# A change to a kernel

A Trainium2 kernel in raw Bass. Each change is traced through the code before it is run; then its result is given, and at the end why.

## The inputs

From the reference program:

~~~python
D_MODEL = 1024
BATCH = 1
SEQ = 256
DEPTH = 1
CONV_CH = 512
CONV_WIDTH = 31
N_HEADS = 8
HEAD_DIM = 64
ATTN_W = N_HEADS * HEAD_DIM
MOBA_BLOCK = 256
MOBA_TOPK = 3
Q_CHUNK = 128
N_EXPERTS = 32
TOP_K = 4
D_FF = D_MODEL
SWIGLU_LIMIT = 7.0
SWIGLU_ALPHA = 1.702
MOE_ROWS = 256
N_IN = 2 * CONV_CH + 3 * ATTN_W + 2 * D_MODEL
EPS = 1e-6
kernel_name = "hybrid_conformer_moba_moe_block"
_drawn_inputs = setup_inputs
def setup_inputs(seed: int = 0) -> dict:
    key = jax.random.key(seed)
    ks = jax.random.split(key, 20)
    L, D, C, A, E, F = DEPTH, D_MODEL, CONV_CH, ATTN_W, N_EXPERTS, D_FF
    n = jax.random.normal
    f32 = jnp.float32
    return {
        "x": n(ks[0], (BATCH, SEQ, D), f32),
        "norm1_g": 1.0 + 0.01 * n(ks[1], (L, D), f32),
        "w_in": n(ks[2], (L, D, N_IN), f32) * D ** -0.5,
        "b_gates": 0.01 * n(ks[3], (L, 2 * D), f32),
        "conv_dw": n(ks[4], (L, CONV_WIDTH, C), f32) * CONV_WIDTH ** -0.5,
        "conv_dw_b": 0.01 * n(ks[5], (L, C), f32),
        "conv_ln_g": 1.0 + 0.01 * n(ks[6], (L, C), f32),
        "conv_ln_b": 0.01 * n(ks[7], (L, C), f32),
        "w_conv_out": n(ks[8], (L, C, D), f32) * C ** -0.5,
        "q_norm_g": 1.0 + 0.01 * n(ks[9], (L, HEAD_DIM), f32),
        "k_norm_g": 1.0 + 0.01 * n(ks[10], (L, HEAD_DIM), f32),
        "w_attn_out": n(ks[11], (L, A, D), f32) * A ** -0.5,
        "w_out": n(ks[12], (L, D, D), f32) * D ** -0.5,
        "norm2_g": 1.0 + 0.01 * n(ks[13], (L, D), f32),
        "w_router": n(ks[14], (L, D, E), f32) * D ** -0.5,
        "b_router": 0.01 * n(ks[15], (L, E), f32),
        "w_up_gate": n(ks[16], (L, E, D, 2 * F), f32) * D ** -0.5,
        "b_up_gate": 0.01 * n(ks[17], (L, E, 2 * F), f32),
        "w_down": n(ks[18], (L, E, F, D), f32) * F ** -0.5,
        "b_down": 0.01 * n(ks[19], (L, E, D), f32),
    }
def setup_inputs(seed=0):
    import zlib
    import numpy as np
    out = dict(_drawn_inputs(seed))
    spreads = {}
    factors = {'norm1_g': 2.987,
     'b_gates': 8.0,
     'conv_dw_b': 8.72,
     'conv_ln_g': 68.217,
     'conv_ln_b': 76.35,
     'q_norm_g': 22.674,
     'k_norm_g': 8.0,
     'b_router': 10.332,
     'b_up_gate': 25.768,
     'b_down': 95.153,
     'norm2_g': 12.052}
    for name, (base, spread) in spreads.items():
        noise = np.random.default_rng([zlib.crc32(name.encode()), seed]).standard_normal(out[name].shape)
        drawn = base * np.exp(spread * noise) if base else spread * noise
        out[name] = __import__('jax').numpy.asarray(drawn.astype(out[name].dtype))
    for name, factor in factors.items():
        out[name] = (out[name] * factor).astype(out[name].dtype)
    return out
~~~

## The kernel

This version passes the check below. Parts that the changes do not touch are left out, as marked.

~~~python
import concourse.bass as bass
from concourse import mybir
from contextlib import ExitStack
F32 = mybir.dt.float32
F32R = mybir.dt.float32r
I32 = mybir.dt.int32
U32 = mybir.dt.uint32
ALU = mybir.AluOpType
ACT = mybir.ActivationFunctionType
AX = mybir.AxisListType
P = 128
T = 256
MT = T // P
D = 1024
KD = D // P
# ... lines 16 to 20 left out
E = 32
TOPK = 4
# ... lines 23 to 26 left out
SLOTS = 32
REP = P // SLOTS
WIDE = 64
MAX_TILES = T // SLOTS
ITEMS = TOPK * T // SLOTS + E
T_FIRST, T_EXPERT, T_TILE, T_ORDER = 0, E + 1, E + 1 + ITEMS, E + 1 + 2 * ITEMS
T_LEAD = T_ORDER + E
TABLE = T_LEAD + 1
# ... lines 35 to 41 left out
LARGEST = 3e38
def hybrid_block(nc, x, norm1_g, w_in, b_gates, conv_dw, conv_dw_b, conv_ln_g, conv_ln_b, w_conv_out,
# ... lines 44 to 46 left out
    with ctx:
        def sb(name, shape, dt=F32):
            return ctx.enter_context(nc.sbuf_tensor(name, shape, dt))
# ... lines 50 to 62 left out
        REG_H = sb("reg_h", [P, 2048])
        REG_M = sb("reg_m", [P, 1280])
        REG_R = sb("reg_r", [P, 1152])
# ... lines 66 to 96 left out
        hx = REG_H[:, :].rearrange("p (m d) -> p m d", m=MT)
        uT = REG_U.rearrange("p (k t) -> p k t", k=KD)
        mixT = uT
        u2T = uT
        def features(m):
            return hx[:, m, :].rearrange("t (f k) -> t k f", k=KD)
        rows = REG_R[0:30, 512:640]
# ... lines 104 to 111 stand in the diff
        actT = REG_R[:, 896:1152].rearrange("p (r s) -> p r s", r=KD)
        XT = REG_R[:, 0:KD * SLOTS].rearrange("p (k s) -> p k s", k=KD)
        hot = REG_R[:, 512:512 + MT * SLOTS].rearrange("p (m s) -> p m s", m=MT)
        hotg = REG_R[:, 640:896].rearrange("p (m s) -> p m s", m=MT)
        outs = UP_EVEN[:, 0:2048].rearrange("p (m d) -> p m d", m=MT)
        bdown = REG_M[0:2 * E, 768:1280]
        gT = sb("gates_t", [2 * E, T])
        wr = REG_M[:, 0:KD * E].rearrange("p (k e) -> p k e", k=KD)
# ... lines 120 to 126 stand in the diff
        dwT = REG_M[:, 256:256 + KC * TAPS].rearrange("p (c w) -> p c w", c=KC)
        epst = sb("epst", [P, 1])
        st = sb("st", [P, 24])
        ssqk = sb("ssqk", [P, 2 * MT * HEADS])
        rqk = sb("rqk", [P, 2 * MT * HEADS])
        steep = sb("steep", [P, MT * HEADS])
        mx = sb("mx", [P, 2, 2])
        nmx = sb("nmx", [P, 2, 2])
# ... lines 135 to 144 stand in the diff
        pos = sb("pos", [P, MT, E])
        steps_over = REG_M[0:E, 548:548 + MAX_TILES]
        wide = REG_M[0:E, 556:556 + 1]
        key = REG_M[0:E, 557:557 + 4]
        turn = REG_M[0:E, 561:561 + 1]
        before = REG_M[0:E, 562:562 + E]
        at_turn = REG_M[0:E, 594:594 + E + 1]
        exp_col = REG_M[0:E, 630:630 + 3]
        by_turn = REG_M[0:E, 627:627 + 2]
        later = REG_M[0:E, 629:629 + 1]
        cum = sb("cum", [1, TABLE], I32)
        pick = sb("pick", [P, E])
# ... lines 157 to 159 left out
        bup = sb("bup", [P, 512])
        sel = sb("sel", [P, P])
        ys = sb("ys", [P, 2, 512], F32R)
        hotT = sb("hotT", [P, MT, P], F32R)
        bgc = par[:, 0:16]
        dwb, lng, lnb = par[:, 16:20], par[:, 20:24], par[:, 24:28]
        qg, kg = par[:, 28:29], par[:, 29:30]
        bank = [ctx.enter_context(nc.psum_tensor(f"bank{i}", [P, 512], F32)) for i in range(8)]
        UP, ROWS, GA, YB = bank[0:4]
        GT = ROWS[2 * E:4 * E, T:2 * T]
        def up_columns(a, k, q):
# ... lines 171 to 176 stand in the diff
            return [sem(n) for n in names.split()]
        par_in, g1_in, small_in, bup_in, bdown_in, out_sem = sems("par_in g1_in small_in bup_in bdown_in out_sem")
        x_in = [sem(f"x_in{m}") for m in range(MT)]
        half_in = [[sem(f"half_in{s}_{b}") for b in range(2)] for s in range(2)]
        first_half_used = sem("first_half_used")
# ... lines 182 to 187 left out
        pool_const, expert_const = sems("pool_const expert_const")
        act_step, dve_step, pool_step = sems("act_step dve_step pool_step")
        bank_full = [sem(f"bank_full{i}") for i in range(4)]
        bank_free = [sem(f"bank_free{i}") for i in range(4)]
        ssx, rstd_ready, rstd_row, u_ready, par_full, par_ready = sems("ssx rstd_ready rstd_row u_ready par_full par_ready")
        w_hi_ready, w_lo_ready, u_hi_ready, u_lo_ready = sems("w_hi_ready w_lo_ready u_hi_ready u_lo_ready")
        mix_hi, mix_lo, cv_hi, cv_lo, o_hi = sems("mix_hi mix_lo cv_hi cv_lo o_hi")
        q_copied, qk_std, rqk_ready, qk_scaled, qkT_full, qkT_ready = sems("q_copied qk_std rqk_ready qk_scaled qkT_full qkT_ready")
        s_full, nmx_ready, exp_done, rsm_ready = sems("s_full nmx_ready exp_done rsm_ready")
        p_scaled, t_full, t_read, pv_done, o_read = sems("p_scaled t_full t_read pv_done o_read")
        a_ready, cv_done, csum_ready, norm_ready, cT_ready = sems("a_ready cv_done csum_ready norm_ready cT_ready")
# ... lines 199 to 205 stand in the diff
        up_done = [sem(f"up_done{c}") for c in range(UPS)]
        down_left = sem("down_left")
        down_done = [sem(f"down_done{c}") for c in range(DOWNS)]
        clip_ready, lin_ready, sigm_ready, act_ready, actT_ready = sems("clip_ready lin_ready sigm_ready act_ready actT_ready")
        y_high, y_ready, moe_step = sems("y_high y_ready moe_step")
        out_first, out_second = sems("out_first out_second")
# ... lines 212 to 243 left out
        U_OUT = U_CONV + 4
        U_U2T = U_OUT + 4
        U_LOG = U_U2T + 4
        U_TAB = U_LOG + 1
# ... lines 248 to 255 left out
        def full(eng, u):
            eng.wait_ge(bank_full[u % 4], u // 4 + 1)
        def freed(eng, u):
            eng.wait_ge(bank_free[u % 4], u // 4 + 1)
# ... lines 260 to 273 left out
        def _(sp):
# ... lines 275 to 303 left out
            for r, src in ((28, q_norm_g), (29, k_norm_g)):
                sp.dma_start(rows[r:r + 1, :].rearrange("r (h d) -> r h d", h=2),
                             src.rearrange("(r h d) -> r h d", r=1, h=1).to_broadcast([1, 2, HD])).then_inc(par_in, 16)
# ... lines 307 to 312 left out
            for i in range(3, CONV_W):
                for b in range(2):
                    load_half(i, b)
                if i == 5:
                    for q in range(4):
                        sp.dma_start(bup[q * E:(q + 1) * E, :].rearrange("e (g f) -> e g f", g=2),
                                     b_up_gate.rearrange("e (g h f) -> e g h f", g=2, h=4)[:, :, q, :]).then_inc(bup_in, 16)
# ... lines 320 to 339 left out
                load_down(0, b, 1 + b, 0)
            half_used(sp, OUT_W + 1, 0)
            load_up_rows(0, 0, 1, 0)
            load_down(0, 2, 3, 0)
            used(sp, OUT_W + 1)
# ... lines 345 to 351 stand in the diff
            def items_before(t):
                return sp.value_load(cum[0:1, bass.ds(t + T_FIRST, 1)], min_val=1, max_val=ITEMS - 1)
            def fetch_up(a, e, items):
                n = UPK * 2 * FF
                for c in range(UPS):
                    sp.wait_ge(up_done[c], items)
                    sp.dma_start(up_part(a, c, n), w_up_gate[bass.ds(e, 1), :, :].rearrange("e (p k) n -> p (e k n)", k=KD)[:, n * c:n * c + n]
                                 ).then_inc(up_in[a][c], 16)
            def fetch_up_sooner(a, e, items):
                n = 2 * FF
                for first, end, c, done in ((0, 1, 0, up_row[0]), (1, 2, 0, up_row[1]), (2, 4, 0, up_done[0]),
                                            (4, 6, 1, up_done[1]), (6, 8, 1, up_done[1])):
                    sp.wait_ge(done, items)
# ... lines 365 to 396 left out
            sp.wait_ge(lead_ready, 1)
# ... lines 398 to 402 left out
            sp.wait_ge(cum_ready, 1)
# ... lines 404 to 414 left out
        def _(pool):
            nc.gpsimd.memset(ones[:], 1.0).then_inc(pool_step, 1)
            nc.gpsimd.memset(epst[:], EPS).then_inc(pool_step, 1)
            pool.wait_ge(pool_step, 2)
            nc.gpsimd.affine_select(out=ident[:], in_=ones[:], compare_op=ALU.is_equal, fill=0.0,
# ... lines 420 to 426 stand in the diff
            nc.gpsimd.iota(dist[:, P:3 * P], [[-1, T]], base=P, channel_multiplier=1,
                           allow_small_or_imprecise_dtypes=True).then_inc(pool_step, 1)
            pool.wait_ge(pool_step, 4)
            nc.gpsimd.affine_select(out=dist[:, 0:P], in_=dist[:, 0:P], compare_op=ALU.is_ge, fill=FAR,
                                    base=0, pattern=[[-1, P]], channel_multiplier=1).then_inc(pool_const, 1)
            nc.gpsimd.affine_select(out=dist[:, P:3 * P], in_=dist[:, P:3 * P], compare_op=ALU.is_ge, fill=FAR,
                                    base=P, pattern=[[-1, T]], channel_multiplier=1).then_inc(pool_const, 1)
            nc.gpsimd.memset(hp, 0.0).then_inc(pool_const, 1)
            for h in range(HEADS):
                nc.gpsimd.memset(steep[:].rearrange("p (m h) -> p m h", m=MT)[:, :, h:h + 1], -2.0 ** (8.0 * (h + 1) / HEADS)).then_inc(slopes_set, 1)
            nc.gpsimd.iota(exp_col[:, 1:2], [[0, 1]], base=0, channel_multiplier=1,
                           allow_small_or_imprecise_dtypes=True).then_inc(expert_const, 1)
            nc.gpsimd.iota(exp_col[:, 2:3], [[0, 1]], base=0, channel_multiplier=-1,
                           allow_small_or_imprecise_dtypes=True).then_inc(expert_const, 1)
            pool.wait_ge(expert_const, 2)
            nc.gpsimd.tensor_scalar(later[:], exp_col[:, 1:2], 2.0, None, ALU.is_ge).then_inc(expert_const, 1)
            nc.gpsimd.memset(steps_over[:], 1.0).then_inc(expert_const, 1)
            nc.gpsimd.memset(quarter_of[:], 0.0).then_inc(pool_step, 1)
            pool.wait_ge(pool_step, 5)
            for q in range(4):
                pool.wait_ge(pool_const, 6 + 2 * q)
                nc.gpsimd.tensor_copy(pick[q * E:(q + 1) * E, :], ident[0:E, 0:E]).then_inc(pool_const, 1)
# ... lines 449 to 458 stand in the diff
            def step(ins):
                steps[0] += 1
                ins.then_inc(act_step, 1)
                act.wait_ge(act_step, steps[0])
            act.dma_start(g1c[:], norm1_g.rearrange("(p k) -> p k", k=KD)).then_inc(g1_in, 16)
            for r, src, n in ((16, conv_dw_b, 4), (20, conv_ln_g, 4), (24, conv_ln_b, 4)):
                act.dma_start(rows[r:r + n, :], src.rearrange("(r c) -> r c", c=P)).then_inc(par_in, 16)
            act.dma_start(g2c[:], norm2_g.rearrange("(p k) -> p k", k=KD)).then_inc(par_in, 16)
            act.wait_ge(pool_const, 1)
# ... lines 468 to 471 left out
            nc.scalar.activation(st[:, 2:4], st[:, 0:2], ACT.Sqrt, bias=epst[:], scale=1.0 / D).then_inc(ssx, 1)
            act.dma_start(brt[:], b_router.partition_broadcast(P)).then_inc(small_in, 16)
            act.dma_start(wr[:], w_router.rearrange("(p k) n -> p k n", k=KD)).then_inc(small_in, 16)
# ... lines 475 to 492 left out
            nc.scalar.activation(aT[:, 2:4, :], bank[(U_G + 1) % 4][:].rearrange("p (a b) -> p a b", a=2),
                                 ACT.Identity).then_inc(bank_free[(U_G + 1) % 4], 1)
            for b in range(2):
                weights_high(2, b)
            for b in range(2):
                u = U_G + 2 + b
                full(act, u)
                nc.scalar.activation(sq[:, 2 * b:2 * b + 2, :], bank[u % 4][:].rearrange("p (a b) -> p a b", a=2),
                                     ACT.Sigmoid).then_inc(bank_free[u % 4], 1)
            for b in range(2):
                weights_high(3, b)
            for i, t in enumerate((qn, kn)):
                for m in range(MT):
# ... lines 506 to 513 left out
                    ins.then_inc(bank_free[u % 4], 1)
                    freed(act, u)
                    weights_high(4 + i, m)
            nc.scalar.activation(rqk[:], ssqk[:], ACT.Sqrt, bias=epst[:], scale=1.0 / HD).then_inc(qk_std, 1)
# ... lines 518 to 529 left out
            for i in range(16):
# ... lines 531 to 538 left out
                if 0 <= h < HEADS:
                    act.wait_ge(nmx_ready, 2 * h + 2)
                    s = sc[h % 3]
                    nc.scalar.activation(s[:, 0:P], s[:, 0:P], ACT.Exp, bias=nmx[:, h % 2, 0:1], scale=-1.0,
                                         accum_out=sm[:, h % 2, 0:1]).then_inc(exp_done, 1)
                    nc.scalar.activation(s[:, P:3 * P], s[:, P:3 * P], ACT.Exp, bias=nmx[:, h % 2, 1:2], scale=-1.0,
                                         accum_out=sm[:, h % 2, 1:2]).then_inc(exp_done, 1)
# ... lines 546 to 559 left out
                if 0 <= c < KC and not odd:
                    act.wait_ge(pv_done, 2 * c + 2)
                    nc.scalar.activation(ao_r[0][:, c, :], O_BANK[:, 0:T], ACT.Identity).then_inc(o_hi, 1)
# ... lines 563 to 577 left out
            nc.scalar.activation(st[:, 8:10], VAR_BANK[:, 0:MT], ACT.Sqrt, bias=epst[:], scale=1.0 / CC).then_inc(conv_std, 1)
            for c in range(KC):
                if c % 2 == 0:
                    act.wait_ge(norm_ready, c // 2 + 1)
                nc.scalar.activation(cv[:, c, :], xc[:, c, :], ACT.Silu, bias=lnb[:, c:c + 1], scale=lng[:, c:c + 1]).then_inc(cT_ready, 1)
# ... lines 583 to 598 left out
            for m in range(MT):
                freed(act, U_OUT + m)
                step(nc.scalar.activation(junk2[:, 0:512], hx[:, m, 0:512], ACT.Square, accum_out=st[:, 22 + m:23 + m]))
            step(nc.scalar.activation(st[:, 20:22], st[:, 22:24], ACT.Identity, bias=epst[:], scale=1.0 / D))
            for m in range(MT):
                freed(act, U_OUT + 2 + m)
                step(nc.scalar.activation(junk2[:, 512:1024], hx[:, m, 512:1024], ACT.Square, accum_out=st[:, 12 + m:13 + m]))
                nc.scalar.activation(st[:, 14 + m:15 + m], st[:, 12 + m:13 + m], ACT.Sqrt, bias=st[:, 20 + m:21 + m], scale=1.0 / D).then_inc(std2, 1)
# ... lines 607 to 615 stand in the diff
            for half in range(2):
                act.dma_start(bdown[half * E:(half + 1) * E, :], b_down[:, 512 * half:512 * half + 512]).then_inc(bdown_in, 16)
            items = act.value_load(cum[0:1, E:E + 1], min_val=1, max_val=ITEMS - 1)
            with act.Fori(0, items) as n:
                act.wait_ge(clip_ready, n + 1)
                nc.scalar.activation(ACT_B, ACT_A, ACT.Sigmoid, scale=ALPHA).then_inc(sigm_ready, 1)
                act.wait_ge(hotT_ready, n + 2)
                act.wait_ge(scattered, n + 1)
                for half, done in enumerate((down_left, down_done[DOWNS - 1])):
                    act.wait_ge(done, n + 1)
                    r = slice(half * 64, half * 64 + 64)
                    nc.scalar.activation(ys[0:64, half, :], YB[r, :], ACT.Identity, scale=gslot[r, :]).then_inc(y_high, 1)
            for half, done in enumerate((scattered_left, scattered)):
                act.wait_ge(done, items + 1)
                nc.scalar.activation(outs[:, 0, 512 * half:512 * half + 512], acc[half][:], ACT.Identity).then_inc(out_first, 1)
# ... lines 631 to 633 left out
        def _(dve):
            steps = [0]
            def done(ins):
                steps[0] += 1
                ins.then_inc(dve_step, 1)
                return steps[0]
            def step(ins):
                dve.wait_ge(dve_step, done(ins))
            nc.vector.memset(ys[:].bitcast(F32), 0.0).then_inc(y_ready, 2)
            nc.vector.memset(hotT[:].bitcast(F32), 0.0).then_inc(hotT_ready, 1)
            dve.wait_ge(g1_in, 16)
            for b in range(4):
# ... lines 646 to 649 left out
                ins.then_inc(bank_free[u % 4], 1)
                if b == 0:
                    dve.wait_ge(ssx, 1)
                    nc.vector.reciprocal(st[:, 4:6], st[:, 2:4]).then_inc(rstd_ready, 1)
# ... lines 654 to 656 left out
            for half in range(2):
                ks = slice(4 * half, 4 * half + 4)
                nc.vector.tensor_tensor(uT[:, ks, :], xg[:, ks, :], RSTD_BANK[:, 0:T].unsqueeze(1).to_broadcast([P, 4, T]),
                                        ALU.mult).then_inc(u_ready, 1)
# ... lines 661 to 672 left out
            nc.vector.tensor_tensor(aT[:, 0:2, :], bank[U_G % 4][:].rearrange("p (a b) -> p a b", a=2),
                                    rstd_c.unsqueeze(1).to_broadcast([P, 2, T]), ALU.mult).then_inc(bank_free[U_G % 4], 1)
# ... lines 675 to 780 left out
            nc.vector.reciprocal(st[:, 10:12], st[:, 8:10]).then_inc(conv_rstd, 1)
            dve.wait_ge(rstd_full, 1)
            for b in range(2):
                nc.vector.tensor_tensor(conv_half(xc, b), conv_half(xc, b), VAR_BANK[:, T:2 * T].unsqueeze(1).to_broadcast([P, 2, T]),
                                        ALU.mult).then_inc(norm_ready, 1)
            weights_low(CONV_W, 0)
            def att_mix(b):
                u = U_ATT + b
                full(dve, u)
                nc.vector.tensor_tensor(mixT[:, 2 * b:2 * b + 2, :], bank[u % 4][:].rearrange("p (a b) -> p a b", a=2),
                                        gates[:, 8 + 2 * b:10 + 2 * b, :], ALU.mult).then_inc(bank_free[u % 4], 1)
# ... lines 792 to 801 left out
            def mix_add(b):
# ... lines 803 to 806 left out
                nc.vector.tensor_tensor(prod, bank[u % 4][:].rearrange("p (a b) -> p a b", a=2),
                                        gates[:, 2 * b:2 * b + 2, :], ALU.mult).then_inc(bank_free[u % 4], 1)
                freed(dve, u)
                freed(dve, U_ATT + b)
                nc.vector.tensor_tensor(mixT[:, 2 * b:2 * b + 2, :], mixT[:, 2 * b:2 * b + 2, :], prod, ALU.add).then_inc(mix_ready, 1)
# ... lines 812 to 823 left out
            mix_low(3)
            for b in range(2):
                weights_low(OUT_W + 1, b)
            def add_to_h(n, m):
                u = U_OUT + 2 * n + m
# ... lines 829 to 848 stand in the diff
            def build_rest(slot, e):
                for m in range(MT):
                    nc.vector.tensor_scalar(hotg[:, m, :].rearrange("p (r s) -> p r s", r=REP),
                                            slot.unsqueeze(1).to_broadcast([P, REP, SLOTS]),
                                            pos[:, m, e], None, ALU.is_equal).then_inc(rest_built, 1)
# ... lines 854 to 905 stand in the diff
                nc.vector.transpose(XT, rows[:, 0:256].rearrange("p (f k) -> p k f", k=KD)).then_inc(rows_turned, 1)
# ... lines 907 to 924 stand in the diff
            done(nc.vector.tensor_copy(cum[0:1, T_EXPERT:T_EXPERT + ITEMS], ib[0:1, 64:64 + ITEMS]))
            step(nc.vector.tensor_tensor(trow, iota[0:1, 0:ITEMS], ib[0:1, 128:128 + ITEMS], ALU.subtract))
            nc.vector.tensor_scalar(cum[0:1, T_TILE:T_TILE + ITEMS], trow, MAX_TILES - 1.0, None, ALU.min).then_inc(cum_ready, 1)
            def expert_of(n):
# ... lines 929 to 936 stand in the diff
                build_rest(slot_of(n), bass.ds(expert_of(n), 1))
                following = expert_of(n + 1)
                build_hot(slot_of(n + 1), bass.ds(following, 1))
                dve.wait_ge(up_done[0], n + 1)
                build_sel(bass.ds(following, 1))
                dve.wait_ge(up_done[UPS - 1], n + 1)
                nc.vector.tensor_scalar(ACT_A, UP[:, 0:256], LIMIT, None, ALU.min).then_inc(clip_ready, 1)
                nc.vector.tensor_scalar(ACT_C, UP[:, 256:512], LIMIT, -LIMIT, ALU.min, ALU.max).then_inc(lin_ready, 1)
                dve.wait_ge(lin_ready, n + 1)
                dve.wait_ge(clip_ready, n + 1)
                nc.vector.scalar_tensor_tensor(ACT_C, ACT_C, 1.0, ACT_A, ALU.add, ALU.mult).then_inc(moe_step, 1)
                dve.wait_ge(moe_step, 2 * n + 1)
                dve.wait_ge(sigm_ready, n + 1)
                nc.vector.tensor_tensor(ACT_A, ACT_C, ACT_B, ALU.mult).then_inc(act_ready, 1)
# ... lines 951 to 953 left out
                nc.vector.tensor_copy(hotT[:], GA[:, 0:T].rearrange("p (m t) -> p m t", m=MT)).then_inc(moe_step, 1)
                nc.vector.tensor_copy(gslot[:], GA[:, T:T + 1]).then_inc(hotT_ready, 1)
                rows_turn(n + 1, ROWS)
                rows_scale(n + 1)
                dve.wait_ge(y_ready, 2 * n + 2)
                for half in range(2):
                    r = slice(half * 64, half * 64 + 64)
                    dve.wait_ge(y_high, 2 * n + half + 1)
                    nc.vector.scalar_tensor_tensor(ys[64:P, half, :], YB[r, :], gslot[0:64, :], ys[0:64, half, :].bitcast(F32),
                                                   ALU.mult, ALU.subtract).then_inc(y_ready, 1)
            for half, done in enumerate((scattered_left, scattered)):
                dve.wait_ge(done, items + 1)
                nc.vector.tensor_copy(outs[:, 1, 512 * half:512 * half + 512], acc[2 + half][:]).then_inc(out_second, 1)
        @block.tensor
        def _(pe):
# ... lines 969 to 976 left out
            pe.wait_ge(pool_const, 1)
            for m in range(MT):
                pe.wait_ge(x_in[m], 16)
                for b in range(4):
# ... lines 981 to 983 left out
                    if m == MT - 1:
                        ins.then_inc(bank_full[(U_XT + b) % 4], 1)
# ... lines 986 to 1135 left out
            def branch(i, base, src, b, before=None, after=None):
# ... lines 1137 to 1141 left out
                for c in range(2):
# ... lines 1143 to 1145 left out
                    if c == 1:
                        ins.then_inc(bank_full[u % 4], 1)
                    elif after:
                        after()
            def conv_mean():
                pe.wait_ge(nmx_ready, 2 * HEADS)
                pe.wait_ge(csum_ready, 1)
                mm(MEAN_BANK[:, 0:T], ones[:], csum, start=True, stop=True).then_inc(mean_full, 1)
# ... lines 1154 to 1177 left out
            def transpose_h(m):
                freed(pe, U_OUT + m)
                freed(pe, U_OUT + 2 + m)
                for b in range(2):
                    u = U_U2T + 2 * m + b
                    claim(u)
                    for j in range(4):
# ... lines 1185 to 1196 stand in the diff
            split(OUT_W + 1, 1)
            out_product(OUT_W + 1, 0, 4, 8)
            out_product(OUT_W + 1, 1, 4, 6)
# ... lines 1200 to 1215 stand in the diff
                        ins = mm(o[q * SLOTS:(q + 1) * SLOTS, 0:256], hot[:, m, :], hx[:, m, 256 * q:256 * q + 256],
                                 start=(m == 0), stop=(m == MT - 1))
                ins.then_inc(gathered, 1)
            pe.wait_ge(tab_ready, 1)
            claim(U_TAB)
# ... lines 1221 to 1243 stand in the diff
            mm(o[0:E, 0:1], at_turn[:, 0:E], exp_col[:, 0:1], start=True, stop=True)
            mm(o[0:E, 1:2], at_turn[:, 0:E], exp_col[:, 2:3], start=True, stop=False)
            mm(o[0:E, 1:2], at_turn[:, 1:E + 1], exp_col[:, 1:2], start=False, stop=True)
            mm(o[0:1, 64:64 + E], exp_col[:, 1:2], at_turn[:, 0:E], start=True, stop=True).then_inc(bank_full[U_TURN % 4], 1)
            def gates_turned(m):
# ... lines 1249 to 1255 stand in the diff
            tiles, jump = by_turn[:, 0:1], by_turn[:, 1:2]
            mm(bank[U_ENDS % 4][0:E, 0:1], tri[0:E, 0:E], tiles, start=True, stop=False)
            mm(bank[U_ENDS % 4][0:E, 0:1], ident[0:E, 0:E], tiles, start=False, stop=True).then_inc(bank_full[U_ENDS % 4], 1)
            gates_turned(1).then_inc(gt_full, 1)
            pe.wait_ge(order_ready, 1)
# ... lines 1261 to 1264 left out
            mm(ib[0:1, 128:128 + ITEMS], tiles, past, start=True, stop=True).then_inc(bank_full[U_ITEMS % 4], 1)
            def scatter(n):
                for half, done in enumerate((scattered_left, scattered)):
                    pe.wait_ge(y_ready, 2 * n + 1 + half)
                    for m in range(MT):
                        ins = mm(acc[2 * m + half][:], hotT[:, m, :], ys[:, half, :], start=False, stop=False, skip_group_check=True)
                    ins.then_inc(done, 1)
# ... lines 1272 to 1277 left out
            def tile(n, a, pair, first=False, last=False):
# ... lines 1279 to 1291 left out
                pe.wait_ge(hotT_ready, n + 1)
# ... lines 1293 to 1297 left out
                mm(GA[:, T:T + 1], hotg[:, 1, :], gcur[:, 1:2], start=False, stop=True).then_inc(hotT_full, 1)
                pe.wait_ge(hot_built, MT * n + 2 * MT)
# ... lines 1300 to 1323 left out
            def tiles_of(e, a, pair, last=False):
                first = pe.value_load(cum[0:1, bass.ds(e, 1)], min_val=0, max_val=ITEMS - 1)
                end = pe.value_load(cum[0:1, bass.ds(e + 1, 1)], min_val=1, max_val=ITEMS - 1)
                with pe.Fori(first, end) as n:
                    tile(n, a, pair, last=last)
            end = pe.alloc_register("first_end")
            with pe.Fori(0, end) as n:
                tile(n, 0, 0, first=True)
# ... lines 1332 to 1337 stand in the diff
                    r = slice(half * E, half * E + E)
                    mm(acc[2 * m + half][:], gT[r, m * P:(m + 1) * P], bdown[r, :], start=False, stop=False, skip_group_check=True)
            with pe.Fori(1, E // 2 - 1) as pair:
                for a in range(2):
                    tiles_of(pe.snap(2 * pair + a), a, pair)
# ... lines 1343 to 1345 left out
            pe.wait_ge(hotT_ready, items + 1)
# ... lines 1347 to 1365 left out
~~~

## The check

Each version is built for the chip and then run in the instruction-level simulator with its race detector on. The run must end, and the outputs must be finite and agree with the reference within bounds. A version can fail by a data race, a semaphore race, a deadlock, NaN or inf, wrong values, a read of memory that it has not written, or a refusal by the build. The simulator fills memory that was never written with NaN and refuses most reads of bytes that still belong to an earlier tile. The race detector takes semaphore waits and drains, with what follows from them, as order. Queue order serves between TensorE's matmuls and transposes, except in the row-tile case below; on another engine it does not order a compute instruction's write after an earlier compute instruction's read, whatever the distance. It also counts as data races, when nothing orders them, two engines on one PSUM bank and 32-partition quadrant, reads included; two matmuls from different row tiles of one tiling mode into one bank and quadrant; and two Pool instructions in which different Q7 cores both read or both write the same 16 partitions, the cores being counted from each operand's start partition. A wait on an engine's compute instruction covers its earlier compute instructions. Most reads of SBUF or PSUM bytes last written under another tensor's name are refused, padding included.

## Change 1, to the kernel above

~~~diff
--- before.py
+++ after.py
@@ -104,8 +104,6 @@
         dwr = REG_R[0:TAPS, 0:512]
         sc = [REG_R[:, 384 * i:384 * i + 384] for i in range(3)]
         junk2 = REG_R[:, 0:1024]
-        eq = REG_R[:, 512:768].rearrange("p (m j e) -> p m j e", m=MT, j=TOPK)
-        eqg = REG_R[:, 768:1024].rearrange("p (m j e) -> p m j e", m=MT, j=TOPK)
         trow = REG_R[0:1, 1088:1088 + ITEMS]
         past = REG_R[0:E, 1024:1024 + ITEMS]
         ACT_A, ACT_B, ACT_C = [REG_M[:, 256 * i:256 * i + 256] for i in range(3)]
@@ -120,7 +118,7 @@
         ident = sb("ident", [P, P])
         tri = REG_M[:, 768:768 + P]
         ones = REG_M[:, 896:896 + P]
-        iota = sb("iota", [P, T])
+        iota = sb("iota", [P, T + 1])
         par = sb("par", [P, 30])
         g1c = sb("g1c", [P, KD])
         g2c = sb("g2c", [P, KD])
@@ -135,10 +133,11 @@
         sm = sb("sm", [P, 2, 2])
         rsm = sb("rsm", [P, 2, 2])
         brt = REG_M[:, 516:516 + E]
-        lg = REG_M[:, 380:380 + MT * E].rearrange("p (m e) -> p m e", m=MT)
-        top = REG_M[:, 633:633 + 16].rearrange("p (m j) -> p m j", m=MT)
-        topi = sb("topi", [P, MT, 8], U32)
-        topf = REG_M[:, 649:649 + 16].rearrange("p (m j) -> p m j", m=MT)
+        lg = REG_M[:, 256:256 + MT * (E + 4)].rearrange("p (m e) -> p m e", m=MT)
+        kept = REG_M[:, 665:665 + MT * (E + 4)].rearrange("p (m e) -> p m e", m=MT)
+        ev = REG_M[:, 380:380 + MT * E].rearrange("p (m e) -> p m e", m=MT)
+        parts = REG_R[:, 0:MT * P].rearrange("p (m t) -> p m t", m=MT)
+        top = REG_M[:, 633:633 + 16 * MT].rearrange("p (m a j) -> p m a j", m=MT, a=2)
         gt4 = REG_M[:, 444:444 + MT * TOPK].rearrange("p (m j) -> p m j", m=MT)
         gate = sb("gate", [P, MT, E])
         msk = REG_M[:, 452:452 + MT * E].rearrange("p (m e) -> p m e", m=MT)
@@ -171,6 +170,8 @@
             return up[a][:, k, :].rearrange("p (g f) -> p g f", g=2)[:, :, 256 * q:256 * q + 256]
         S_BANKS, T_BANK, O_BANK = bank[4:6], bank[6], bank[7]
         PAR_BANK, RSTD_BANK = bank[4:6]
+        PARTS = bank[6:8]
+        COUNTS = UP[0:E, 2 * E:2 * E + 1]
         MEAN_BANK, VAR_BANK = bank[4:6]
         acc = bank[4:8]
         def sems(names):
@@ -199,7 +200,8 @@
         slopes_set, mean_full, var_full, conv_std, conv_rstd, rstd_full = sems("slopes_set mean_full var_full conv_std conv_rstd rstd_full")
         gates_ready, mix_ready, out_half = sems("gates_ready mix_ready out_half")
         std2, rstd2, v0_ready, expg, tab_ready = sems("std2 rstd2 v0_ready expg tab_ready")
-        eqg_ready, gate_ready, wide_ready, cum_ready = sems("eqg_ready gate_ready wide_ready cum_ready")
+        parts_full, parts_copied, logits_second, counts_full, counts_read = sems("parts_full parts_copied logits_second counts_full counts_read")
+        gate_ready, wide_ready, cum_ready = sems("gate_ready wide_ready cum_ready")
         gt_full, gt_copied, turn_copied, lead_ready, order_ready = sems("gt_full gt_copied turn_copied lead_ready order_ready")
         hot_built, rest_built, sel_ready, gathered, rows_turned = sems("hot_built rest_built sel_ready gathered rows_turned")
         xt_ready, scattered_left, scattered, hotT_full, hotT_ready = sems("xt_ready scattered_left scattered hotT_full hotT_ready")
@@ -345,7 +347,7 @@
             load_up_rows(0, 1, 2, 0)
             load_up(0, 2, 0)
             load_down(0, 3, 4, 0)
-            full(sp, U_LOG)
+            sp.wait_ge(parts_full, MT)
             load_down(1, 0, 1, 1)
             def expert_of(t):
                 return sp.value_load(cum[0:1, bass.ds(t + T_ORDER, 1)], min_val=0, max_val=E - 1)
@@ -420,7 +422,7 @@
                                     base=0, pattern=[[-1, P]], channel_multiplier=1).then_inc(pool_const, 1)
             nc.gpsimd.affine_select(out=tri[:], in_=ones[:], compare_op=ALU.is_gt, fill=0.0,
                                     base=0, pattern=[[1, P]], channel_multiplier=-1).then_inc(pool_const, 1)
-            nc.gpsimd.iota(iota[:], [[1, T]], base=0, channel_multiplier=0,
+            nc.gpsimd.iota(iota[:], [[1, T + 1]], base=0, channel_multiplier=0,
                            allow_small_or_imprecise_dtypes=True).then_inc(pool_const, 1)
             nc.gpsimd.iota(dist[:, 0:P], [[-1, P]], base=0, channel_multiplier=1,
                            allow_small_or_imprecise_dtypes=True).then_inc(pool_step, 1)
@@ -449,10 +451,6 @@
                 pool.wait_ge(pool_const, 7 + 2 * q)
                 nc.gpsimd.memset(quarter_of[q * E:(q + 1) * E, q * SLOTS:(q + 1) * SLOTS], 1.0).then_inc(pool_const, 1)
             pool.wait_ge(pool_const, 14)
-            pool.wait_ge(eqg_ready, 1)
-            nc.gpsimd.tensor_tensor(eqg[:, :, 0:2, :], eqg[:, :, 0:2, :], eqg[:, :, 2:4, :], ALU.add).then_inc(pool_step, 1)
-            pool.wait_ge(pool_step, 6)
-            nc.gpsimd.tensor_tensor(gate[:], eqg[:, :, 0, :], eqg[:, :, 1, :], ALU.add).then_inc(gate_ready, 1)
         @block.scalar
         def _(act):
             steps = [0]
@@ -607,9 +605,10 @@
             nc.scalar.activation(mx[:, 0, 0:1], epst[:], ACT.Exp)
             act.wait_ge(v0_ready, 1)
             for m in range(MT):
-                ins = nc.scalar.activation(gt4[:, m, :], top[:, m, 0:TOPK], ACT.Exp, bias=st[:, 16 + m:17 + m],
-                                           accum_out=st[:, 18 + m:19 + m])
-            ins.then_inc(expg, 1)
+                nc.scalar.activation(gt4[:, m, :], top[:, m, 0, 0:TOPK], ACT.Exp, bias=st[:, 16 + m:17 + m],
+                                     accum_out=st[:, 18 + m:19 + m]).then_inc(expg, 1)
+            for m in range(MT):
+                nc.scalar.activation(ev[:, m, :], lg[:, m, 0:E], ACT.Exp, bias=st[:, 16 + m:17 + m]).then_inc(expg, 1)
             act.wait_ge(gt_full, 1)
             nc.scalar.activation(gT[:], GT, ACT.Identity).then_inc(gt_copied, 1)
             act.wait_ge(cum_ready, 1)
@@ -829,20 +828,6 @@
                 full(dve, u)
                 hs = hx[:, m, n * 512:(n + 1) * 512]
                 nc.vector.tensor_tensor(hs, hs, bank[u % 4][:], ALU.add).then_inc(bank_free[u % 4], 1)
-            for m in range(MT):
-                add_to_h(0, m)
-            for m in range(MT):
-                add_to_h(1, m)
-                for b in range(2):
-                    u = U_U2T + 2 * m + b
-                    full(dve, u)
-                    nc.vector.tensor_tensor(u2T[:, 4 * b:4 * b + 4, m * P:(m + 1) * P],
-                                            bank[u % 4][:].rearrange("p (a b) -> p a b", a=4),
-                                            g2c[:, 4 * b:4 * b + 4].unsqueeze(2).to_broadcast([P, 4, P]),
-                                            ALU.mult).then_inc(bank_free[u % 4], 1)
-            dve.wait_ge(std2, MT)
-            nc.vector.reciprocal(st[:, 6:8], st[:, 14:16]).then_inc(rstd2, 1)
-            dve.wait_ge(rstd2, 1)
             def build_hot(slot, e):
                 for m in range(MT):
                     nc.vector.tensor_scalar(hot[:, m, :], slot, pos[:, m, e], st[:, 6 + m:7 + m], ALU.is_equal, ALU.mult).then_inc(hot_built, 1)
@@ -854,52 +839,70 @@
                     nc.vector.tensor_scalar(gcur[:, m:m + 1], gate[:, m, e], 1.0, None, ALU.mult).then_inc(rest_built, 1)
             def build_sel(e):
                 nc.vector.tensor_scalar(sel[:], quarter_of[:], pick[:, e], None, ALU.mult).then_inc(sel_ready, 1)
+            done(nc.vector.memset(lg[:, :, E:E + 4], -LARGEST))
+            done(nc.vector.memset(top[:, :, 1, 0:4], -LARGEST))
             dve.wait_ge(pool_const, 14)
             build_sel(slice(0, 1))
+            for m in range(MT):
+                add_to_h(0, m)
+            def copy_parts(m):
+                dve.wait_ge(parts_full, m + 1)
+                nc.vector.tensor_copy(parts[:, m, :], PARTS[m][:, 0:P]).then_inc(parts_copied, 1)
+            for m in range(MT):
+                add_to_h(1, m)
+                if m == 1:
+                    copy_parts(0)
+                for b in range(2):
+                    u = U_U2T + 2 * m + b
+                    full(dve, u)
+                    nc.vector.tensor_tensor(u2T[:, 4 * b:4 * b + 4, m * P:(m + 1) * P],
+                                            bank[u % 4][:].rearrange("p (a b) -> p a b", a=4),
+                                            g2c[:, 4 * b:4 * b + 4].unsqueeze(2).to_broadcast([P, 4, P]),
+                                            ALU.mult).then_inc(bank_free[u % 4], 1)
+            dve.wait_ge(std2, MT)
+            nc.vector.reciprocal(st[:, 6:8], st[:, 14:16]).then_inc(rstd2, 1)
+            dve.wait_ge(rstd2, 1)
+            dve.wait_ge(small_in, 32)
+            def biased(m, logits):
+                return nc.vector.scalar_tensor_tensor(lg[:, m, 0:E], logits, st[:, 6 + m:7 + m], brt[:], ALU.mult, ALU.add)
+            def choose(m):
+                step(nc.vector.max(top[:, m, 0, :], lg[:, m, 0:E]))
+                step(nc.vector.match_replace(kept[:, m, :], top[:, m, :, 0:4], lg[:, m, :], LARGEST))
+                nc.vector.tensor_tensor(msk[:, m, :], kept[:, m, 0:E], lg[:, m, 0:E], ALU.not_equal).then_inc(tab_ready, 1)
             full(dve, U_LOG)
-            dve.wait_ge(small_in, 32)
-            for m in range(MT):
-                ins = nc.vector.scalar_tensor_tensor(lg[:, m, :], bank[U_LOG % 4][:, m * E:(m + 1) * E], st[:, 6 + m:7 + m],
-                                                     brt[:], ALU.mult, ALU.add)
-            ins.then_inc(bank_free[U_LOG % 4], 1)
+            biased(0, bank[U_LOG % 4][:, 0:E]).then_inc(bank_free[U_LOG % 4], 1)
+            copy_parts(1)
             freed(dve, U_LOG)
-            for m in range(MT):
-                last = done(nc.vector.max(top[:, m, :], lg[:, m, :]))
-            dve.wait_ge(dve_step, last)
-            nc.vector.tensor_scalar(st[:, 16:18], top[:, :, 0], -1.0, None, ALU.mult).then_inc(v0_ready, 1)
-            for m in range(MT):
-                last = done(nc.vector.max_index(topi[:, m, :], top[:, m, :], lg[:, m, :]))
-            dve.wait_ge(dve_step, last)
-            step(nc.vector.tensor_copy(topf[:], topi[:]))
-            full_shape = [P, MT, TOPK, E]
-            step(nc.vector.tensor_tensor(eq, iota[:, 0:E].unsqueeze(1).unsqueeze(1).to_broadcast(full_shape),
-                                         topf[:, :, 0:TOPK].unsqueeze(3).to_broadcast(full_shape), ALU.is_equal))
-            nc.vector.tensor_reduce(msk[:], eq.rearrange("p m j e -> p m e j"), AX.X, ALU.add).then_inc(tab_ready, 1)
-            dve.wait_ge(expg, 1)
-            step(nc.vector.reciprocal(st[:, 18:20], st[:, 18:20]))
-            step(nc.vector.tensor_tensor(gt4[:], gt4[:], st[:, 18:20].unsqueeze(2).to_broadcast([P, MT, TOPK]), ALU.mult))
-            nc.vector.tensor_tensor(eqg, eq, gt4[:].unsqueeze(3).to_broadcast(full_shape), ALU.mult).then_inc(eqg_ready, 1)
+            choose(0)
+            dve.wait_ge(logits_second, 1)
+            step(biased(1, UP[:, 0:E]))
+            choose(1)
+            nc.vector.tensor_scalar(st[:, 16:18], top[:, :, 0, 0], -1.0, None, ALU.mult).then_inc(v0_ready, 1)
+            dve.wait_ge(counts_full, 1)
+            dve.wait_ge(expert_const, 4)
+            nc.vector.tensor_scalar(wide[:], COUNTS, float(WIDE), later[:], ALU.is_gt, ALU.mult).then_inc(wide_ready, 1)
+            slot_starts = iota[0:E, 0:T].rearrange("e (k s) -> e k s", s=SLOTS)[:, 1:MAX_TILES, 0]
+            nc.vector.tensor_scalar(steps_over[:, 1:MAX_TILES], slot_starts, COUNTS, None, ALU.is_lt).then_inc(counts_read, 1)
+            dve.wait_ge(counts_read, 1)
+            step(nc.vector.tensor_reduce(exp_col[:, 0:1], steps_over[:], AX.X, ALU.add))
             full(dve, U_TAB)
             tb = bank[U_TAB % 4]
-            cn = tb[0:E, 2 * E:2 * E + 1]
-            dve.wait_ge(expert_const, 4)
-            nc.vector.tensor_scalar(wide[:], cn, float(WIDE), later[:], ALU.is_gt, ALU.mult).then_inc(wide_ready, 1)
-            dve.wait_ge(tab_ready, 1)
-            step(nc.vector.scalar_tensor_tensor(pos[:], tb[:, 0:2 * E].rearrange("p (m e) -> p m e", m=MT), 1.0, msk[:],
-                                                ALU.add, ALU.mult))
-            step(nc.vector.tensor_scalar(pos[:], pos[:], -1.0, None, ALU.add))
-            dve.wait_ge(eqg_ready, 1)
-            build_hot(iota[:, 0:SLOTS], slice(0, 1))
-            slot_starts = iota[0:E, 0:T].rearrange("e (k s) -> e k s", s=SLOTS)[:, 1:MAX_TILES, 0]
-            nc.vector.tensor_scalar(steps_over[:, 1:MAX_TILES], slot_starts, cn, None, ALU.is_lt).then_inc(bank_free[U_TAB % 4], 1)
-            freed(dve, U_TAB)
-            step(nc.vector.tensor_reduce(exp_col[:, 0:1], steps_over[:], AX.X, ALU.add))
+            dve.wait_ge(tab_ready, MT)
+            pos_made = done(nc.vector.scalar_tensor_tensor(pos[:], tb[:, 0:2 * E].rearrange("p (m e) -> p m e", m=MT), 1.0, msk[:],
+                                                           ALU.add, ALU.mult))
             full(dve, U_WIDE)
             w = bank[U_WIDE % 4][0:E, 0:1]
             step(nc.vector.scalar_tensor_tensor(key[:, 0:1], exp_col[:, 1:2], -2.0, w, ALU.add, ALU.subtract))
             step(nc.vector.tensor_scalar(key[:, 1:2], w, float(WIDE_EVERY), WIDE_FIRST + 0.5, ALU.mult, ALU.add))
+            dve.wait_ge(wide_ready, 1)
             step(nc.vector.tensor_scalar(key[:, 2:3], key[:, 1:2], key[:, 0:1], wide[:], ALU.subtract, ALU.mult))
             nc.vector.tensor_tensor(key[:, 3:4], key[:, 2:3], key[:, 0:1], ALU.add).then_inc(bank_free[U_WIDE % 4], 1)
+            dve.wait_ge(dve_step, pos_made)
+            build_hot(iota[:, 1:1 + SLOTS], slice(0, 1))
+            dve.wait_ge(expg, 2 * MT)
+            step(nc.vector.reciprocal(st[:, 18:20], st[:, 18:20]))
+            for m in range(MT):
+                nc.vector.scalar_tensor_tensor(gate[:, m, :], ev[:, m, :], st[:, 18 + m:19 + m], msk[:, m, :], ALU.mult, ALU.mult).then_inc(gate_ready, 1)
             freed(dve, U_WIDE)
             def rows_turn(n, rows):
                 dve.wait_ge(gathered, n + 1)
@@ -907,18 +910,18 @@
             def rows_scale(n):
                 dve.wait_ge(rows_turned, n + 1)
                 nc.vector.tensor_tensor(XT, XT, g2c[:].unsqueeze(2).to_broadcast([P, KD, SLOTS]), ALU.mult).then_inc(xt_ready, 1)
-            rows_turn(0, GA)
             full(dve, U_KEYS)
             step(nc.vector.tensor_scalar(before[:], bank[U_KEYS % 4][0:E, 0:E], key[:, 3:4], None, ALU.is_lt))
             step(nc.vector.tensor_reduce(turn[:], before[:], AX.X, ALU.add))
             nc.vector.tensor_scalar(at_turn[:], iota[0:E, 0:E + 1], turn[:], None, ALU.is_equal).then_inc(bank_free[U_KEYS % 4], 1)
-            rows_scale(0)
-            nc.vector.tensor_copy(cum[0:1, T_LEAD:T_LEAD + 1], exp_col[0:1, 0:1]).then_inc(lead_ready, 1)
+            rows_turn(0, GA)
             full(dve, U_TURN)
             nc.vector.tensor_copy(by_turn[:], bank[U_TURN % 4][0:E, 0:2]).then_inc(turn_copied, 1)
             nc.vector.tensor_copy(cum[0:1, T_ORDER:T_ORDER + E], bank[U_TURN % 4][0:1, 64:64 + E]).then_inc(order_ready, 1)
             full(dve, U_ENDS)
             nc.vector.tensor_scalar(past, iota[0:E, 0:ITEMS], bank[U_ENDS % 4][0:E, 0:1], None, ALU.is_ge).then_inc(bank_free[U_ENDS % 4], 1)
+            rows_scale(0)
+            nc.vector.tensor_copy(cum[0:1, T_LEAD:T_LEAD + 1], exp_col[0:1, 0:1]).then_inc(lead_ready, 1)
             full(dve, U_ITEMS)
             ib = bank[U_ITEMS % 4]
             done(nc.vector.tensor_copy(cum[0:1, T_FIRST:T_FIRST + E + 1], ib[0:1, 0:E + 1]))
@@ -929,8 +932,8 @@
                 return dve.value_load(cum[0:1, bass.ds(n + T_EXPERT, 1)], min_val=0, max_val=E - 1)
             def slot_of(n):
                 j = dve.value_load(cum[0:1, bass.ds(n + T_TILE, 1)], min_val=0, max_val=MAX_TILES - 1)
-                return iota[:, bass.ds(j * SLOTS, SLOTS)]
-            dve.wait_ge(gate_ready, 1)
+                return iota[:, bass.ds(j * SLOTS + 1, SLOTS)]
+            dve.wait_ge(gate_ready, MT)
             dve.wait_ge(cum_ready, 1)
             items = dve.value_load(cum[0:1, E:E + 1], min_val=1, max_val=ITEMS - 1)
             with dve.Fori(0, items) as n:
@@ -1185,12 +1188,15 @@
                         k = 4 * b + j
                         ins = nc.tensor.transpose(bank[u % 4][:, j * P:(j + 1) * P], features(m)[:, k, :], ident[:])
                     ins.then_inc(bank_full[u % 4], 1)
-            def logits(m, b):
+            def logit_parts(m, b):
                 freed(pe, U_U2T + 2 * m + b)
-                for k in range(4 * b, 4 * b + 4):
-                    ins = mm(bank[U_LOG % 4][:, m * E:(m + 1) * E], u2T[:, k, m * P:(m + 1) * P], wr[:, k, :],
-                             start=(k == 0), stop=(k == KD - 1))
+                for q in range(4):
+                    k = 4 * b + q
+                    ins = mm(PARTS[m][q * E:(q + 1) * E, 0:P], wr[:, k, :], u2T[:, k, m * P:(m + 1) * P],
+                             start=(b == 0), stop=(b == 1), skip_group_check=True)
                 return ins
+            def clear(j):
+                mm(acc[j][:], hotT[:, 0, :], ys[:, 0, :], start=True, stop=False, skip_group_check=True)
             split(OUT_W + 1, 0)
             out_product(OUT_W + 1, 0, 0, 4)
             out_product(OUT_W + 1, 1, 0, 4).then_inc(out_half, 1)
@@ -1200,16 +1206,23 @@
             transpose_h(0)
             out_product(OUT_W + 1, 1, 6, 8)
             pe.wait_ge(small_in, 32)
+            logit_parts(0, 0)
+            logit_parts(0, 1).then_inc(parts_full, 1)
+            transpose_h(1)
+            pe.wait_ge(pool_const, 14)
+            pe.wait_ge(parts_copied, 1)
             claim(U_LOG)
-            logits(0, 0)
-            transpose_h(1)
-            logits(0, 1)
-            logits(1, 0)
-            logits(1, 1).then_inc(bank_full[U_LOG % 4], 1)
-            def seed(j):
-                return mm(acc[j][:], ident[:], hx[:, j // 2, j % 2 * 512:(j % 2 + 1) * 512], start=True, stop=False, skip_group_check=True)
-            for j in range(3):
-                seed(j)
+            mm(bank[U_LOG % 4][:, 0:E], parts[:, 0, :], pick[:], start=True, stop=True).then_inc(bank_full[U_LOG % 4], 1)
+            pe.wait_ge(y_ready, 2)
+            pe.wait_ge(hotT_ready, 1)
+            for j in range(2):
+                clear(j)
+            logit_parts(1, 0)
+            logit_parts(1, 1).then_inc(parts_full, 1)
+            pe.wait_ge(parts_copied, 2)
+            mm(UP[:, 0:E], parts[:, 1, :], pick[:], start=True, stop=True).then_inc(logits_second, 1)
+            for j in range(2, 4):
+                clear(j)
             def gather(o):
                 for m in range(MT):
                     for q in range(REP):
@@ -1221,23 +1234,25 @@
             tb = bank[U_TAB % 4]
             mm(tb[:, 0:E], tri[:], msk[:, 0, :], start=True, stop=True)
             mm(tb[:, E:2 * E], ones[:], msk[:, 0, :], start=True, stop=False)
-            mm(tb[:, E:2 * E], tri[:], msk[:, 1, :], start=False, stop=True)
-            mm(tb[0:E, 2 * E:2 * E + 1], msk[:, 0, :], ones[:, 0:1], start=True, stop=False)
-            mm(tb[0:E, 2 * E:2 * E + 1], msk[:, 1, :], ones[:, 0:1], start=False, stop=True).then_inc(bank_full[U_TAB % 4], 1)
+            pe.wait_ge(tab_ready, MT)
+            mm(COUNTS, msk[:, 0, :], ones[:, 0:1], start=True, stop=False)
+            mm(COUNTS, msk[:, 1, :], ones[:, 0:1], start=False, stop=True).then_inc(counts_full, 1)
+            mm(tb[:, E:2 * E], tri[:], msk[:, 1, :], start=False, stop=True).then_inc(bank_full[U_TAB % 4], 1)
             pe.wait_ge(wide_ready, 1)
             claim(U_WIDE)
             mm(bank[U_WIDE % 4][0:E, 0:1], tri[0:E, 0:E], wide[:], start=True, stop=True).then_inc(bank_full[U_WIDE % 4], 1)
-            seed(3)
-            pe.wait_ge(hot_built, MT)
-            gather(GA)
+            def bias(n):
+                pe.wait_ge(sel_ready, n + 1)
+                mm(UP[:], sel[:], bup[:], start=True, stop=False, skip_group_check=True)
+            pe.wait_ge(counts_read, 1)
+            pe.wait_ge(bup_in, 64)
+            bias(0)
             freed(pe, U_WIDE)
             claim(U_KEYS)
             mm(bank[U_KEYS % 4][0:E, 0:E], key[:, 3:4].to_broadcast([E, E]), ident[0:E, 0:E], start=True, stop=True).then_inc(bank_full[U_KEYS % 4], 1)
-            def bias(n):
-                pe.wait_ge(sel_ready, n + 1)
-                mm(UP[:], sel[:], bup[:], start=True, stop=False, skip_group_check=True)
-            pe.wait_ge(bup_in, 64)
-            bias(0)
+            freed(pe, U_LOG)
+            pe.wait_ge(hot_built, MT)
+            gather(GA)
             freed(pe, U_KEYS)
             claim(U_TURN)
             o = bank[U_TURN % 4]
@@ -1249,7 +1264,7 @@
                 for half in range(2):
                     ins = mm(GT[half * E:(half + 1) * E, m * P:(m + 1) * P], gate[:, m, :], ident[:], start=True, stop=True)
                 return ins
-            pe.wait_ge(gate_ready, 1)
+            pe.wait_ge(gate_ready, MT)
             gates_turned(0)
             pe.wait_ge(turn_copied, 1)
             claim(U_ENDS)
@@ -1332,6 +1347,8 @@
                 pe.wait_ge(cum_ready, 1)
                 pe.reg_load(end, cum[0:1, 1:2])
             tiles_of(1, 1, 0)
+            for j in range(4):
+                mm(acc[j][:], ident[:], hx[:, j // 2, j % 2 * 512:(j % 2 + 1) * 512], start=False, stop=False, skip_group_check=True)
             pe.wait_ge(bdown_in, 32)
             for m in range(MT):
                 for half in range(2):
~~~

### Trace

1. Inventory, in diff order.
- `eq`, `eqg` removed from REG_R.
- `iota` widens to T + 1 = 257 columns.
- `lg` moves to REG_M 256:328. New: `kept` at 665:737, `ev` at 380:444, `parts` = REG_R 0:256. `top` becomes 633:665. `topi`, `topf` are gone.
- `PARTS` = banks 6, 7; `COUNTS` = UP (bank 0) column 64, partitions 0:32.
- Semaphores: parts_full, parts_copied, logits_second, counts_full and counts_read come; eqg_ready goes.
- SP waits on parts_full instead of U_LOG.
- Pool: iota pattern of T + 1; both gate additions removed.
- ACT: two gt4 exponentials and two `ev` exponentials, each on expg.
- DVE: memsets, `build_sel` hoisted, `copy_parts`, `choose`, counts, tables, gate; `rows_turn` and `rows_scale` moved; slots taken from iota + 1.
- PE: `logit_parts`, `clear`, summing matmuls, COUNTS in UP, bias and gather moved, residual added to acc late.

2. Logit arithmetic. `logit_parts(m, b)` with q = 0..3 writes `PARTS[m][q * E:(q + 1) * E, 0:P]` with k = 4b + q. For b = 0 the start flag is set on each of four quadrants; for b = 1 it is not. The Trainium skill's PSUM page says that a start clears bits over the bank times only the quadrants written, so quadrant q = 3's start leaves q = 0 alone. After both passes, partition 32q + e holds k = q plus k = 4 + q. `pick` holds four stacked identities, so `parts[:, m, :]` transposed times `pick[:]` gives the sum of eight k terms, [128, 32]. The values are right.

3. Banks 6 and 7. Are PARTS overwritten while DVE reads them? `pe.wait_ge(parts_copied, 2)` stands before `clear(2)` and `clear(3)`, and the earlier clears hit banks 4 and 5. Closed. The clears multiply hotT and ys, zeroed by DVE memsets and covered by `pe.wait_ge(y_ready, 2)` and `pe.wait_ge(hotT_ready, 1)`. They yield zero and set the bits, so the later residual matmuls with `start=False` add.

4. `parts` in SBUF. `parts = REG_R[:, 0:MT * P]` is columns 0..255. Who else touches them at that time? `junk2 = REG_R[:, 0:1024]`, and ACT runs `nc.scalar.activation(junk2[:, 0:512], hx[:, m, 0:512], ACT.Square, ...)` for m = 0 and 1. Columns 0..255 are shared on all 128 partitions. What orders ACT's two writes against DVE's `nc.vector.tensor_copy(parts[:, m, :], PARTS[m][:, 0:P])`?

5. ACT side. Square m waits on `freed(act, U_OUT + m)`, which DVE's `add_to_h(0, m)` supplies. Its own completion raises only act_step, through `step`. The first increment another engine awaits after it is std2, on the Sqrt following the second-half squares.

6. DVE side, by hand. `add_to_h(0, 0)`, `add_to_h(0, 1)`; loop m = 0: `add_to_h(1, 0)`, then units U_U2T and U_U2T + 1; loop m = 1: `add_to_h(1, 1)`, then `copy_parts(0)`, which waits on parts_full 1 and writes REG_R 0:128. `dve.wait_ge(std2, MT)` stands after this loop. So std2 orders only `copy_parts(1)`, which writes 128:256.

7. Could ACT's completion arrive through PE? parts_full 1 comes after `transpose_h(0)`, `out_product(OUT_W + 1, 1, 6, 8)`, `pe.wait_ge(small_in, 32)`, and `freed(pe, U_U2T + b)`. `transpose_h(0)` waits on bank_free of U_OUT and U_OUT + 2, which DVE raises. small_in comes from DMAs that ACT issued near its start, long before the squares. The weights split for OUT_W + 1 may depend on ACT lines 583 to 598, but those stand ahead of the squares in ACT's queue. A wait on an ACT compute instruction covers earlier compute instructions of ACT, never later ones. `full(dve, U_OUT + 3)` follows the same PE stream, and no PE wait on act_step or std2 is printed on this stretch.

8. Could the order run the other way, with ACT's write after the copy? ACT's first squares wait only on U_OUT and U_OUT + 1 being freed, both before the copy in DVE order. Neither direction has an edge. ACT's write of `junk2[:, 0:512]`, m = 0 or 1, and DVE's write of `parts[:, 0, :]` are an unordered write pair. A late Square would also replace the partial logits by squares of h. The passing code used `eq` (REG_R 512:768) on DVE only after the std2 wait, and that protection does not reach the new copy.

9. Remaining places. Selection: `max` gives eight values; `match_replace` takes `top[:, m, :, 0:4]`, the four best and four times -LARGEST, which match the four padded columns. `kept` differs from `lg` in exactly four real columns, so msk is right. The `step` calls cover the memsets, since the count includes them.

10. UP. `logit_parts(1, 0)` waits for U_U2T + 2 to be freed; whether that is bank 0 depends on numbering not printed. COUNTS is written after `pe.wait_ge(tab_ready, MT)`, past `biased(1)`'s read. Bias waits on `counts_read`, whose increment sits on the last COUNTS read. Whether U_WIDE avoids bank 0, and U_TURN avoids GA, rests on lines 248 to 255, left out. No finding there.

11. Gates. expg reaches 4 = 2 * MT before DVE uses st 18:20 and `ev`; gate_ready reaches MT = 2, as PE and DVE await. Slots: pos now holds rank + 1 for chosen tokens and 0 otherwise, and iota from j * 32 + 1 runs up to 256 at j = 7, inside 257 columns. Consistent.

12. Weighing. The match, gate and slot changes hold on paper. The REG_R overlap of steps 4 to 8 is present on every schedule, because the detector goes by waits rather than luck of timing, and it falls before the routing tables. Forecast: a data race between ACT's scratch squares and DVE's first `copy_parts`. The unseen unit numbering is the smaller uncertainty.

Verdict before the run: it fails with a data race (chance of passing: 8 in 100).

### Result

The version failed with a data race.

~~~text
RaceCondition: Single-core race (core 0)
WRITE(reg_r) without proper synchronization with prior op WRITE(reg_r) which is Activation instruction #159, but this WRITE is only synchronized with Activation instructions through #156.
Prior Instruction I-800 : ACT Activation wait:S[bank_free3]>=8 out=[dt.float32@reg_r_set:[[1152, 128], [1, 512]], dt.float32@st_set+23:[[24, 128], [1, 1]]] in=[dt.float32@reg_h_set+1024:[[2048, 128], [1, 512]], 0, 1, 0] func=ActivationFunctionType.Square  update:S[act_step]++1
Current Instruction I-1356 : DVE TensorCopy wait:S[parts_full]>=1 out=[dt.float32@reg_r_set:[[1152, 128], [1, 128]]] in=[dt.float32@bank6_set:[[512, 128], [1, 128]]]  update:S[parts_copied]++1
~~~

## Trying a fix

Steps 4 to 8 found this. ACT #159, I-800, is the m = 1 `junk2[:, 0:512]` Square; DVE I-1356 is `copy_parts(0)`, synchronized only through #156. A wait on `std2` 1 covers both first-half Squares and needs no left-out step count.

~~~diff
--- before.py
+++ after.py
@@ -852,4 +852,5 @@
                 add_to_h(1, m)
                 if m == 1:
+                    dve.wait_ge(std2, 1)
                     copy_parts(0)
                 for b in range(2):
~~~

The first `std2` increment follows both first-half Squares on ACT, so the copy becomes ordered after them; second-half Squares touch only columns 512 and up. ACT needs units U_OUT to U_OUT + 2 freed for it, which DVE has done already, so no cycle arises. The later wait for MT stays valid. The remaining risk is a fault hidden behind this one, chiefly in the unprinted numbering of the table units or reuse of bank 0. Chance of passing: 85 in 100.

The patched version deadlocked.

~~~text
DeadlockException: Deadlock detected!
simulate(): machine quiescent with 22 timeline(s) still parked — deadlock:
  core 0 I-1414: parked on SemWait { wait: SyncWait { sync_type: semaphore, id: 142, ant_name: Some("bank_full3"), wait_mode: sem_ge_imm, wait_value: Some(11), wait_reg: None }, receive_overhead_ns: 7 }
  core 0 I-1416: parked on DeviceAcquire { device: Engine { engine: DVE, component: WAIT_STAGE }, role: OTHER, parts: DeviceParts { mask: 65535, mode: 0 } }
  core 0 I-1418: parked on DeviceAcquire { device: Engine { engine: DVE, component: WAIT_STAGE }, role: OTHER, parts: DeviceParts { mask: 65535, mode: 0 } }
  core 0 I-1420: parked on DeviceAcquire { device: Engine { engine: DVE, component: WAIT_STAGE }, role: OTHER, parts: DeviceParts { mask: 65535, mode: 0 } }
[cut]
~~~

### A second try, on top of the first

The reported race is gone, and a deadlock it hid now shows. The message, which is cut, parks I-1414 at `bank_full3` 11; the rows after it are queued at DVE's wait stage. With `u // 4 + 1`, bank 3 and count 11 mean unit 43, likely U_KEYS. Change 1 turned the `steps_over` increment of `bank_free[U_TAB % 4]` into `counts_read` and gave none to the `pos` product, now the last DVE reader of U_TAB. `claim(U_KEYS)` likely waits for the bank's previous unit, 39, likely U_TAB, which is never freed. PE therefore stops before the KEYS matmul, while DVE waits for it. A repair must free U_TAB once, after its read. The `pos` instruction is that place; `build_hot` can then wait by `freed(dve, U_TAB)` in place of `pos_made`.

~~~diff
--- before.py
+++ after.py
@@ -890,6 +890,6 @@
             tb = bank[U_TAB % 4]
             dve.wait_ge(tab_ready, MT)
-            pos_made = done(nc.vector.scalar_tensor_tensor(pos[:], tb[:, 0:2 * E].rearrange("p (m e) -> p m e", m=MT), 1.0, msk[:],
-                                                           ALU.add, ALU.mult))
+            nc.vector.scalar_tensor_tensor(pos[:], tb[:, 0:2 * E].rearrange("p (m e) -> p m e", m=MT), 1.0, msk[:],
+                                           ALU.add, ALU.mult).then_inc(bank_free[U_TAB % 4], 1)
             full(dve, U_WIDE)
             w = bank[U_WIDE % 4][0:E, 0:1]
@@ -899,5 +899,5 @@
             step(nc.vector.tensor_scalar(key[:, 2:3], key[:, 1:2], key[:, 0:1], wide[:], ALU.subtract, ALU.mult))
             nc.vector.tensor_tensor(key[:, 3:4], key[:, 2:3], key[:, 0:1], ALU.add).then_inc(bank_free[U_WIDE % 4], 1)
-            dve.wait_ge(dve_step, pos_made)
+            freed(dve, U_TAB)
             build_hot(iota[:, 1:1 + SLOTS], slice(0, 1))
             dve.wait_ge(expg, 2 * MT)
~~~

The one missing increment returns, so bank 3's count again matches its units and PE can claim the bank for the KEYS matmul. `pos` is the last read of U_TAB, and its completion still precedes `build_hot` through `freed(dve, U_TAB)`. Dropping one `done` is harmless, since `steps[0]` counts only real increments. The left-out body of `claim` and the unit numbers are inferred, and later moved blocks have not yet run, so some doubt stays. Chance of passing: 87 in 100.

The patched version passed the check.

The run confirms both patches together: the wait on `std2` was in the deadlocked version too, but no run tested the second patch without it. The patched version was not run on a chip. The patch cures both faults. It gives up the overlap of `copy_parts(0)`, and of the DVE work queued behind it, with ACT work up to the first Sqrt, and no other part of the change. That U_KEYS is unit 43, and what `claim` does, were guessed, since those lines are left out.

## Why change 1 failed

Two rules decide the case. The first comes from the message (a write needs synchronization with the prior write) and from the Trainium skill's architecture overview: engines run in parallel and order only through semaphores. Before the change `eq` and `eqg` were written after the wait on `std2`.

The second: where a later `claim` or `freed` waits for a unit, its free count must rise once, on or after its last read. Before the change the `steps_over` instruction raised it, after the reads for `pos`.

The overview calls unsynchronized access to shared memory a real hazard, so a chip could lose partial logits.

The trace in hindsight. The forecast was right, by the right cause. Steps 4 to 8 decided it, and they hold. The result settles the open doubt of step 7.

One fault was missed. Change 1 drops the only printed `then_inc(bank_free[U_TAB % 4], 1)`. With the race mended the kernel deadlocked, and the patched version, which puts the increment back, passed. Step 10, which leaned on left-out lines for the banks, looked at bank choice and not at this count.

To carry over. When a buffer carved from a shared region gains an earlier writer, check every other name on those columns for a wait that already holds at the new place. When a read that carried a bank's free increment is rewritten, check that the increment still stands somewhere.
